# A change to a kernel

A Trainium2 kernel in raw Bass. Each change is traced through the code before it is run; then its result is given, and at the end why.

## The inputs

From the reference program:

~~~python
D_MODEL = 1024
BATCH = 1
SEQ = 256
DEPTH = 1
GRID_W = 64
CTX_LEN = 256
RMS_EPS = 1e-6
N_MOD = 6
NA_HEADS = 8
NA_HEAD_DIM = 64
NA_WIDTH = NA_HEADS * NA_HEAD_DIM
WIN_ROWS = 8
WIN_COLS = 16
NA_QCB = 16
NA_KCB = 32
HG_HEADS = 4
HG_DK = 128
HG_DV = 128
HG_KEY_WIDTH = HG_HEADS * HG_DK
HG_WIDTH = HG_HEADS * HG_DV
HG_CHUNK = 64
GQA_Q_HEADS = 8
GQA_KV_HEADS = 2
GQA_HEAD_DIM = 64
GQA_Q_WIDTH = GQA_Q_HEADS * GQA_HEAD_DIM
GQA_KV_WIDTH = GQA_KV_HEADS * GQA_HEAD_DIM
GQA_BLOCK = 128
ROPE_THETA = 10000.0
N_BRANCHES = 3
BRANCH_W = 512
N_GROUPS = 4
EXPERTS_PER_GROUP = 4
N_EXPERTS = N_GROUPS * EXPERTS_PER_GROUP
TOP_K = 2
EXPERT_HIDDEN = 512
IN_SPLITS = (NA_WIDTH, NA_WIDTH, NA_WIDTH,
             HG_KEY_WIDTH, HG_KEY_WIDTH, HG_KEY_WIDTH, HG_WIDTH, HG_WIDTH,
             GQA_Q_WIDTH, GQA_KV_WIDTH, GQA_KV_WIDTH,
             D_MODEL, D_MODEL, D_MODEL)
kernel_name = 'hybrid_na_hgrn2_gqa_hmoe_dit'
_drawn_inputs = setup_inputs
def setup_inputs(seed: int = 0) -> dict:
    key = jax.random.key(seed)
    ks = iter(jax.random.split(key, 32))
    d = D_MODEL
    def nrm(shape, s):
        return jax.random.normal(next(ks), shape, jnp.float32) * s
    return {
        'x': nrm((BATCH, SEQ, d), 1.0),
        'c': nrm((BATCH, d), 1.0),
        'ctx': nrm((BATCH, CTX_LEN, d), 1.0),
        'c_ctx': nrm((d,), 1.0),
        'w_ada': nrm((DEPTH, d, N_MOD * d), 0.5 * d ** -0.5),
        'b_ada': nrm((DEPTH, N_MOD * d), 0.02),
        'g_mix': 1.0 + nrm((DEPTH, d), 0.1),
        'g_ffn': 1.0 + nrm((DEPTH, d), 0.1),
        'w_in': nrm((DEPTH, d, IN_COLS), d ** -0.5),
        'na_rpb': nrm((DEPTH, NA_HEADS, 2 * WIN_ROWS - 1, 2 * WIN_COLS - 1), 0.1),
        'hg_lb_logits': nrm((DEPTH, 2, HG_KEY_WIDTH), 1.0),
        'hg_norm_g': 1.0 + nrm((DEPTH, HG_DV), 0.1),
        'gqa_qnorm_g': 1.0 + nrm((DEPTH, GQA_HEAD_DIM), 0.1),
        'gqa_knorm_g': 1.0 + nrm((DEPTH, GQA_HEAD_DIM), 0.1),
        'w_branch': nrm((DEPTH, N_BRANCHES, BRANCH_W, d), BRANCH_W ** -0.5),
        'w_out': nrm((DEPTH, d, d), d ** -0.5),
        'w_group_router': nrm((DEPTH, d, N_GROUPS), d ** -0.5),
        'b_group_router': nrm((DEPTH, N_GROUPS), 0.01),
        'w_expert_router': nrm((DEPTH, d, N_EXPERTS), d ** -0.5),
        'b_expert_router': nrm((DEPTH, N_EXPERTS), 0.01),
        'w_exp_gate': nrm((DEPTH, N_EXPERTS, d, EXPERT_HIDDEN), d ** -0.5),
        'w_exp_up': nrm((DEPTH, N_EXPERTS, d, EXPERT_HIDDEN), d ** -0.5),
        'w_exp_down': nrm((DEPTH, N_EXPERTS, EXPERT_HIDDEN, d), EXPERT_HIDDEN ** -0.5),
        'g_final': 1.0 + nrm((d,), 0.1),
    }
def setup_inputs(seed=0):
    import zlib
    import numpy as np
    out = dict(_drawn_inputs(seed))
    spreads = {}
    factors = {'b_ada': 3.642,
     'g_mix': 2.972,
     'na_rpb': 8.0,
     'hg_norm_g': 4.031,
     'gqa_qnorm_g': 8.0,
     'gqa_knorm_g': 8.0,
     'b_group_router': 53.874,
     'b_expert_router': 64.0,
     'g_ffn': 4.481}
    for name, (base, spread) in spreads.items():
        noise = np.random.default_rng([zlib.crc32(name.encode()), seed]).standard_normal(out[name].shape)
        drawn = base * np.exp(spread * noise) if base else spread * noise
        out[name] = jnp.asarray(drawn.astype(out[name].dtype))
    for name, factor in factors.items():
        out[name] = (out[name] * factor).astype(out[name].dtype)
    return out
~~~

## The kernel

This version passes the check below. Parts that the changes do not touch are left out, as marked.

~~~python
import numpy as np
import concourse.bass as bass
from concourse import mybir
from concourse.alu_op_type import AluOpType as ALU
from contextlib import ExitStack
F32 = mybir.dt.float32
I32 = mybir.dt.int32
I8 = mybir.dt.int8
ACT = mybir.ActivationFunctionType
AX = mybir.AxisListType
P = 128
D = 1024
KD = D // P
L = 256
NT = L // P
GRID = 64
ROWS = L // GRID
WR, WC = 8, 16
HD = 64
NH = 8
HGH = 4
NE = 16
NG = 4
EPG = NE // NG
EH = 512
KH = EH // P
BW = NH * HD
CAP = 64
PAIRS = NE // 2
MAXPASS = L // CAP
EPS = 1e-6
QSCALE = HD ** -0.5
NEG = -1e30
RB = ROWS + 2
ROUTES = NG + NE
FRONT = ["ff", "fb", "hq", "hg", "hi", "nk", "nq", "nv", "gq", "gkv"]
# ... lines 37 to 47 stand in the diff
MIX_K = KD // MIXES
def taken(n):
# ... lines 50 to 60 left out
FILLS = [f for g in FRONT if g[:3] != "out" for f in group_fills(g)]
FILLS += [(f"out{i}", t, "dve") for t in range(NT) for i in range(2)]
PBANKS = 3
WARM = (7, 4, 1, 3)
BANK_OF = [7 if f[:2] == ("ff", 3) else n % PBANKS for n, f in enumerate(FILLS)]
ROW_GROUPS = (4, 5, 10, 11)
POOLED = (6, 7, 8, 9, 4, 5, 10, 11)
# ... lines 68 to 76 left out
UNITS = [(k, t, c) for k in ("na", "gq") for t in range(NT) for c in range(4)]
# ... lines 78 to 88 left out
def ada_in_step(i):
    return [POOLED[i]] if 0 <= i < LOOP_SUMS else []
# ... lines 91 to 95 left out
def shared_no(name, i=0):
    return SHARED.index((name, i))
# ... lines 98 to 104 stand in the diff
        shared = banks[3:5]
        score = banks[5:7]
        pv_bank = banks[7]
        route_bank = (banks[7], banks[6])
        def at(start, *dims):
            n = int(np.prod(dims))
            v = sb[:, start:start + n]
            if len(dims) == 2:
                v = v.rearrange("p (a b) -> p a b", b=dims[1])
            if len(dims) == 3:
                v = v.rearrange("p (a b c) -> p a b c", b=dims[1], c=dims[2])
            return v
        slot = [at(i * SLOT, SLOT) for i in range(9)]
# ... lines 118 to 142 left out
        C0 = F0 + 8192
# ... lines 144 to 147 left out
        x_nat = at(C0 + 2048, NT, D)
# ... lines 149 to 156 left out
        h_sb = at(C0, KD, P)
        g_last = at(C0 + 4096, D)
        he = at(C0 + 5120, EH)
        sl = at(C0 + 5632, EH)
        heT = at(C0 + 6656, KH, P)
        y_sb = at(C0 + 7168, D)
        S0 = at(C0 + 7168, 8, P)
        row2 = at(C0 + 7168, D)
        bT = at(C0 + 8192, 4, L)
        na_q = at(C0 + 9216, 4, L)
        aT = na_q
        slot.append(at(C0 + 8192, SLOT))
        gq = at(C0 + 10240, NT, 512)
        gqT = at(C0 + 11264, 4, L)
# ... lines 171 to 178 stand in the diff
        def keep(n, *dims):
            v = at(pos[0], *dims) if dims else at(pos[0], n)
            pos[0] += n
            assert pos[0] <= TOTAL, pos[0]
            return v
        small = keep(SMALL)
        def sm(name):
# ... lines 186 to 191 stand in the diff
        lower, span = keep(8), keep(8)
# ... lines 193 to 200 stand in the diff
        zeros = at(C0 + 512, 256)
        ones_now = at(C0 + 768, P)
        r_all = keep(2 * ROUTES, NT, ROUTES)
        r_gm, r_gs, r_sm = keep(2), keep(2), keep(2)
        r_m1, r_m2, r_w1, r_w2, r_d = keep(2), keep(2), keep(2), keep(2), keep(2)
        r_shift, r_const = keep(KD * ROUTES, KD, ROUTES), keep(ROUTES)
        x1_part, x1_bias = keep(4), keep(2)
        r_t, r_sel, r_eg = keep(8, NT, NG), keep(8, NT, NG), keep(8, NT, NG)
        r_em, r_et = keep(32, NT, NE), keep(32, NT, NE)
        oh1, oh2 = keep(32, NT, NE), keep(32, NT, NE)
        member, comb, posm = keep(32, NT, NE), keep(32, NT, NE), keep(32, NT, NE)
        count, over = keep(1), keep(3)
# ... lines 213 to 227 stand in the diff
        masks = ctx.enter_context(nc.sbuf_tensor("masks", [P, LEVELS - 1, P], I8))
        passes = ctx.enter_context(nc.sbuf_tensor("passes", [1, 1], I32))
        def sem(name):
            return ctx.enter_context(nc.semaphore(name))
# ... lines 232 to 238 left out
        w_in_ = [sem(f"weights_in{i}") for i in range(SLOTS)]
        w_used = sem("weights_used")
        ada_in, ada_part_used, ada_summed = [sem("ada_in0"), sem("ada_in1")], sem("ada_part_used"), sem("ada_summed")
# ... lines 242 to 252 left out
        g_sum, g_root, g_rec, gqa_ready = sem("g_sum"), sem("g_root"), sem("g_rec"), sem("gqa_ready")
# ... lines 254 to 259 left out
        x1_ready, x1_sum, x1_root, xn_ready = sem("x1_ready"), sem("x1_sum"), sem("x1_root"), sem("xn_ready")
        x1_bias_ready, x1_rec = sem("x1_bias_ready"), sem("x1_rec")
        xT_ready = sem("xT_ready")
# ... lines 263 to 266 left out
        choice_ready = sem("choice_ready")
        token_of_ready, token_sum, token_rows_ready = sem("token_of_ready"), sem("token_sum"), sem("token_rows_ready")
# ... lines 269 to 276 stand in the diff
        he_ready, turned, heT_ready = sem("he_ready"), sem("hidden_turned"), sem("heT_ready")
        down_ready, y_out = sem("down_ready"), sem("y_out")
# ... lines 279 to 287 left out
            eng.wait_ge(out_by[who], count_)
        def ada_place(g):
# ... lines 290 to 295 stand in the diff
            return v[:, :, :, 0, :].rearrange("p s b m -> p b s m")
        @block.sync
        def _(sp):
# ... lines 299 to 324 stand in the diff
                sp.dma_start(ada_mix[g].rearrange("p a b -> p (a b)"), d["ada_mix"][g, :, :]).then_inc(mix_in[g], 16)
                cols = slice(1024 * g, 1024 * g + 1024)
                sp.dma_start(slot[0][:, cols], d["front_w"][0, :, cols]).then_inc(ff_in[g], 16)
# ... lines 328 to 330 left out
            for n, name in enumerate(FRONT):
                if name == "ff":
                    continue
                if earlier(n):
# ... lines 335 to 344 stand in the diff
                if name == "hq":
# ... lines 346 to 351 left out
                if name in PARTS_AFTER:
                    for q in range(PARTS * PARTS_AFTER.index(name), PARTS * PARTS_AFTER.index(name) + PARTS):
                        if q > 1:
                            sp.wait_ge(ada_part_used, q - 1)
                        sp.dma_start(ada_part[q % 2], d["ada_w"][q, :, :]).then_inc(ada_in[q % 2], 16)
                if name == "gate2":
                    sp.wait_ge(b_ready, 1)
                    sp.dma_start(b_rows, d["b_rows"][:, 0:2, :]).then_inc(brow_in, 16)
                    sp.dma_start(row5.rearrange("p (a b) -> p a b", a=2), d["b_rows"][:, 2:4, :]).then_inc(row5_in, 16)
# ... lines 361 to 383 stand in the diff
                with sp.Fori(1, n_pass) as p:
                    with sp.Fori(0, PAIRS) as j:
# ... lines 386 to 392 stand in the diff
                    sp.wait_ge(fin_by["act" if i == 0 else "dve"], t + 1)
                    sp.dma_start(d["out"][t * P:t * P + P, cols], normed[:, t, cols]).then_inc(stored, 16)
            sp.wait_ge(stored, 16 * 2 * NT)
        @block.gpsimd
        def _(pool):
# ... lines 398 to 406 left out
                pool.tensor_tensor(c_, sm("cos"), gn, ALU.mult)
# ... lines 408 to 410 left out
            for q in range(PARTS * len(POOLED)):
# ... lines 412 to 426 left out
                if q % PARTS == PARTS - 1:
                    pool.sem_inc(ada_summed, 1)
# ... lines 429 to 450 left out
            pool.tensor_tensor(kx, kx, gk, ALU.mult).then_inc(gqa_ready, 1)
# ... lines 452 to 457 left out
            pool.wait_ge(up_ready, LAST)
            pool.wait_ge(y_stored, 16 * LAST)
            for q in range(2 * NT):
                pool.dma_start(y_back[:, q, :], d["y_rows"][q * P:q * P + P, :]).then_inc(y_in[q], 16)
            pool.nop()
        @block.scalar
        def _(act):
            act.dma_start(cvec, d["cvec"]).then_inc(c_in, 16)
            act.dma_start(small[:, 0:SMALL_FIRST], d["small_w"][:, 0:SMALL_FIRST]).then_inc(first_in, 16)
            for k in range(0, KD, 2):
                act.wait_ge(x_in[k // 2], 16)
                act.activation(sq[:, k, :], hT[:, k, :], ACT.Square).then_inc(sq_by["act"], 1)
# ... lines 470 to 475 left out
            act.activation(rstd_row, pv_bank[:, :], ACT.Sqrt, bias=sm("eps"), scale=1.0 / D).then_inc(rms_root, 1)
            for g in range(MIXES):
# ... lines 478 to 480 left out
                act.activation(ada_rows[:, g % 2, :], score[g % 2][:, :], ACT.Copy).then_inc(mix_out, 1)
            act.wait_ge(lb_in, 1)
            act.activation(lb_e, lb_e, ACT.Exp).then_inc(lb_ready, 1)
            def fill(n):
# ... lines 485 to 496 left out
                elif name == "hi":
                    act.activation(v_hg[:, i, :], ps[:, :], ACT.Copy).then_inc(done, 1)
                elif name == "nk":
                    act.activation(na_k[:, i, :], ps[:, :], ACT.Copy).then_inc(done, 1)
                elif name == "nq":
                    act.activation(na_q[:, 2 * i:2 * i + 2, :], two, ACT.Copy, scale=QSCALE).then_inc(done, 1)
                elif name == "nv":
                    if i == 0:
                        act.wait_ge(silu_hg, 2)
                    act.activation(na_v[:, i, :], ps[:, :], ACT.Copy).then_inc(done, 1)
                elif name == "gq":
                    act.activation(gq[:, i, :], ps[:, :], ACT.Copy).then_inc(done, 1)
                elif name == "gkv":
                    act.activation(gkv[:, 2 * i:2 * i + 2, :], two, ACT.Copy).then_inc(done, 1)
                elif name[:4] == "gate":
# ... lines 512 to 514 left out
                    act.activation(gates[:, c:c + 2, :], two, ACT.Copy).then_inc(done, 1)
            def level_keys(v):
# ... lines 517 to 519 left out
                act.activation(dst, two_halves(A0 + 7168, 3 * HALF, m, HALF), ACT.Copy).then_inc(k_level_ready, 1)
# ... lines 521 to 530 left out
            act.activation(o_tmp, o_sb, ACT.Square).then_inc(o_sq, 1)
            fill(fill_no("nv", 3))
            for i in range(2):
                act.wait_ge(shared_ready, shared_no("osq", i) + 1)
                act.activation(o_tmp[:, 2 * i:2 * i + 2, :],
                               shared[shared_no("osq", i) % 2][:, :].rearrange("p (a b) -> p a b", a=2),
                               ACT.Sqrt, bias=sm("eps"), scale=1.0 / P).then_inc(shared_out, 1)
            for i in range(STEPS):
                for e in range(2):
# ... lines 540 to 542 left out
                    act.activation(probs[:, e, :], score[e][:, :], ACT.Exp, bias=nmax[:, 2 * i + e:2 * i + e + 1],
                                   accum_out=sums[:, 2 * i + e:2 * i + e + 1]).then_inc(exp_ready, 1)
                for n in FILLER_AT[i]:
                    fill(n)
                if i == G_STEP:
                    act.wait_ge(g_sum, 1)
                    act.activation(g_ms, g_ms, ACT.Sqrt, bias=sm("eps"), scale=1.0 / HD).then_inc(g_root, 1)
# ... lines 550 to 553 left out
            act.activation(stat[:, 4:5], sm("eps"), ACT.Sqrt)
            for t in range(NT):
                for i in range(2):
                    u = 2 * t + i
                    cols = slice(512 * i, 512 * i + 512)
                    if u == 3:
                        act.wait_ge(xT_ready, 3)
# ... lines 561 to 567 stand in the diff
                        act.activation(x1_bias[:, t:t + 1], x1_part[:, u:u + 1], ACT.Identity, bias=sm("eps"),
                                       scale=1.0 / D).then_inc(x1_bias_ready, 1)
                act.wait_ge(x1_bias_ready, t + 1)
# ... lines 571 to 577 stand in the diff
            act.activation(r_eg, r_eg, ACT.Exp).then_inc(gexp_out, 1)
            act.wait_ge(gexp_in, 2)
            act.activation(r_d, r_d, ACT.Exp).then_inc(gexp_out, 1)
            def pair(n):
                act.wait_ge(gate_ready, n + 1)
                act.wait_ge(he_ready, n)
                act.activation(sl, banks[2][:, :], ACT.Silu).then_inc(silu_ready, 1)
                act.wait_ge(turned, n + 1)
                act.wait_ge(down_ready, 2 * n)
                act.activation(heT, banks[6][:, :].rearrange("p (a b) -> p a b", b=P), ACT.Copy).then_inc(heT_ready, 1)
            for n in range(PAIRS):
                pair(n)
            act.wait_ge(passes_ready, 2)
# ... lines 591 to 597 stand in the diff
                    with act.Fori(0, PAIRS) as j:
                        pair(p * PAIRS + j)
                act.wait_ge(later_passes, 1)
            act.activation(stat[:, 5:6], sm("eps"), ACT.Sqrt)
# ... lines 602 to 605 left out
            act.activation(fin_bias, fin_part[:, 0:NT], ACT.Identity, bias=sm("eps"), scale=1.0 / D)\
               .then_inc(fin_bias_ready, 1)
            for t in range(NT):
# ... lines 609 to 612 left out
                act.activation(stat[:, 2 + t:3 + t], fin_part[:, NT + t:NT + t + 1], ACT.Sqrt, bias=fin_bias[:, t:t + 1],
                               scale=1.0 / D).then_inc(fin_root, 1)
# ... lines 615 to 620 left out
        def _(pe):
            def take_slot(n):
                pe.wait_ge(w_in_[SLOT_OF[n]], 16 * len([m for m in earlier(n) + [n] if m]))
# ... lines 624 to 718 left out
            def outputs():
                pe.wait_ge(xy_ready, LEVELS + 2)
                pe.wait_ge(shared_out, shared_no("lev8", 1) + 1)
                for i in range(2):
                    ps = take_shared(shared_no("o", i))
                    for hh in range(2):
                        h = 2 * i + hh
                        for t in range(NT):
                            o = ps[:, hh * L + t * P:hh * L + (t + 1) * P]
                            cols = slice(h * P, (h + 1) * P)
# ... lines 729 to 740 left out
            def turn_gqa():
                pe.wait_ge(gqa_ready, 1)
# ... lines 743 to 753 left out
            def ada_turn(g):
                pe.wait_ge(ada_summed, POOLED.index(g) + 1)
# ... lines 756 to 763 left out
            def scores(i):
                kind, t, c = UNITS[i]
# ... lines 766 to 779 left out
            def values(i):
                kind, t, c = UNITS[i]
# ... lines 782 to 890 left out
            def turn_tokens(t, h):
                pe.wait_ge(x1_ready, 2 * t + h + 1)
# ... lines 893 to 899 left out
                ins.then_inc(xT_ready, 1)
# ... lines 901 to 927 left out
            for i, g in enumerate(POOLED[LOOP_SUMS:]):
                pe.wait_ge(ada_summed, LOOP_SUMS + i + 1)
                pe.matmul(banks[4 + i][:, :], ones, ada_sum[g], start=True, stop=True).then_inc(row5_ready, 1)
# ... lines 931 to 937 left out
            pe.wait_ge(xn_ready, NT)
            def gather(n, S, halves=range(2)):
                if 0 in halves:
                    pe.wait_ge(cut_ready, n + 1)
                    pe.wait_ge(h_out, 2 * n)
# ... lines 943 to 949 stand in the diff
                pe.wait_ge(token_of_ready, 1)
                if n:
                    pe.wait_ge(token_rows_ready, 2 * n)
                for t in range(NT):
# ... lines 954 to 1004 stand in the diff
                for t in range(NT):
                    ins = pe.transpose(banks[7][:, t * P:(t + 1) * P], SW_now[:, t, :], ident)
                ins.then_inc(turn_ready, 1)
            def scatter(n, halves=range(2)):
                pe.wait_ge(cutT_ready, n - (LAST - 1))
                for i in halves:
                    pe.wait_ge(y_out, 2 * n + (i + 1))
                    for t in range(NT):
                        pe.matmul(banks[(0, 1, 7, 2)[2 * i + t]][:, :], ST_now[:, t, :], y_sb[:, i * 512:(i + 1) * 512],
# ... lines 1014 to 1021 stand in the diff
                    gather(n + 1, S_now[(n + 1) % 2], (0,))
                if n == LAST:
                    turn_weighted(n)
                turn_hidden(n)
                if n < LAST:
                    gather(n + 1, S_now[(n + 1) % 2], (1,))
# ... lines 1028 to 1035 stand in the diff
            with pe.If(n_pass > 1):
                with pe.Fori(1, n_pass) as p:
                    with pe.Fori(0, PAIRS) as j:
                        n = p * PAIRS + j
# ... lines 1040 to 1052 stand in the diff
        def _(dve):
            steps = [0]
# ... lines 1055 to 1068 left out
            def add_ada(g):
# ... lines 1070 to 1077 left out
                else:
                    parts, dst = ps[:, :].rearrange("p (c q) -> p c q", c=4), mod[:, 4 * g:4 * g + 4, 0]
                    dve.tensor_reduce(dst, parts, AX.X, ALU.add).then_inc(shared_out, 1)
            b_ada = sm("b_ada")
            dve.wait_ge(first_in, 16)
            for g in range(MIXES):
# ... lines 1084 to 1086 left out
                parts = shared_wait(shared_no("mix", g))[:, :].rearrange("p (c q s) -> p c s q", c=4, q=4)[:, :, 0:2, :]
# ... lines 1088 to 1199 left out
            def o_reciprocal(i):
                dve.wait_ge(shared_out, shared_no("osq", i) + 1)
                half = o_tmp[:, 2 * i:2 * i + 2, :]
                dve.reciprocal(half, half).then_inc(o_rec, 1)
# ... lines 1204 to 1212 left out
            def gqa_squares():
# ... lines 1214 to 1218 left out
                dve.tensor_reduce(g_ms, g_sq.rearrange("p (a b) -> p a b", b=HD), AX.X, ALU.add).then_inc(g_sum, 1)
# ... lines 1220 to 1223 left out
            def maxima(i):
                kind, t, c = UNITS[i]
# ... lines 1226 to 1268 left out
            dve.wait_ge(shared_out, shared_no("ada", POOLED[LOOP_SUMS - 1]) + 1)
# ... lines 1270 to 1277 left out
            dve_out = out_by["dve"]
            for n in range(fill_no("br0"), fill_no("out0")):
# ... lines 1280 to 1286 left out
                if b == 0:
                    dve.tensor_tensor(y, ps, g, ALU.mult).then_inc(dve_out, 1)
                else:
                    link(dve.tensor_tensor(g, ps, g, ALU.mult))
                    dve.wait_ge(dve_out, 4 * (b - 1) + i + 1)
                    dve.tensor_tensor(y, y, g, ALU.add).then_inc(dve_out, 1)
            dve.wait_ge(shift_sum, 1)
            link(dve.tensor_reduce(r_const, pv_bank[:, 64:64 + KD * ROUTES].rearrange("p (k n) -> p n k", k=KD), AX.X, ALU.add))
            dve.tensor_tensor(r_const, r_const, sm("router_b"), ALU.add).then_inc(const_ready, 1)
            dve.wait_ge(xnat_in, 16)
            def residual(n):
# ... lines 1298 to 1326 stand in the diff
            logits(0)
# ... lines 1328 to 1398 left out
            def modulate(n):
                dve.wait_ge(up_ready, n)
                for i in range(2):
                    dve.wait_ge(gather_ready, 2 * n + (i + 1))
                    for c in range(4):
                        k = 4 * i + c
                        ins = dve.tensor_scalar(h_sb[:, k, :], banks[i][:, c * P:(c + 1) * P], A_ffn[:, k:k + 1],
                                                mod[:, 3 * KD + k, 0:1], ALU.mult, ALU.add)
                    ins.then_inc(h_out, 1)
            def gated(n):
                dve.wait_ge(silu_ready, n + 1)
                dve.wait_ge(up_ready, n + 1)
                dve.wait_ge(turned, n)
                dve.tensor_tensor(he, sl, banks[3][:, :], ALU.mult).then_inc(he_ready, 1)
            def turned_out(n):
                dve.wait_ge(turn_ready, n - (LAST - 1))
# ... lines 1415 to 1426 stand in the diff
                dve.wait_ge(token_sum, n + 1)
                for e in range(2):
                    part = slice(e * CAP, (e + 1) * CAP)
                    dve.tensor_scalar(token_rows[part, n:n + 1], banks[7][part, 384 + 2 * n + e:385 + 2 * n + e], 1024.0, None,
                                      ALU.add).then_inc(token_rows_ready, 1)
            def experts_out(n, halves=range(2)):
                if isinstance(n, int):
                    dve.wait_ge(y_stored, 16 * n)
                for i in halves:
                    dve.wait_ge(down_ready, 2 * n + (i + 1))
                    cols = slice(512 * i, 512 * i + 512)
                    dve.tensor_tensor(y_sb[:, cols], banks[4 + i][:, :], row5[:, cols], ALU.mult).then_inc(y_out, 1)
            def gathered_back(rows):
                for q in rows:
                    dve.wait_ge(y_in[q], 16)
# ... lines 1442 to 1449 stand in the diff
            modulate(0)
# ... lines 1451 to 1456 left out
            for i in range(2):
                dve.wait_ge(row5_ready, i + 1)
                part = row5[:, 512 * i:512 * i + 512]
                dve.tensor_tensor(part, part, banks[4 + i][:, :], ALU.add).then_inc(row5_out, 1)
            dve.wait_ge(row5_out, 2)
            gated(0)
            for n in range(1, LAST + 1):
# ... lines 1464 to 1467 left out
                if n + 1 < PAIRS:
                    select(S_now[(n + 1) % 2], n + 1)
                else:
# ... lines 1471 to 1476 stand in the diff
            experts_out(LAST, (0,))
            gathered_back((2 * NT - 1,))
            scattered(LAST, (0,))
# ... lines 1480 to 1482 left out
            experts_out(LAST, (1,))
            scattered(LAST, (1,))
            with dve.If(n_pass > 1):
                with dve.Fori(1, n_pass) as p:
                    dve.drain()
                    dve.tensor_scalar(posm, posm, -float(CAP), None, ALU.add)
                    dve.drain()
# ... lines 1490 to 1498 left out
                dve.drain()
                dve.sem_inc(later_passes, 1)
                scaled_tokens()
                dve.drain()
            dve.drain()
            dve.sem_inc(xg_ready, NT)
            for t in range(NT):
# ... lines 1506 to 1512 stand in the diff
for _name, *_dims in (("ident", P), ("eps", 1), ("b_ada", 48), ("g_mix", KD),
                      ("ones", P), ("upto", P), ("iota", CAP), ("limits", MAXPASS - 1),
                      ("rank", NE), ("first_slot", NE), ("token", NT), ("g_ffn", KD), ("lb", 8), ("hg_g", 1),
                      ("gqn", HD), ("gqn_swapped", HD), ("gkn", HD), ("gkn_swapped", HD),
                      ("router_b", ROUTES), ("router", KD, 32), ("cos", NT, HD), ("sin", NT, HD)):
    SM[_name] = (SMALL, _dims)
    SMALL += int(np.prod(_dims))
SMALL_FIRST = SM["ones"][0]
def columns(v):
    return v.reshape(-1, P).T
def shape_constants():
# ... lines 1524 to 1527 left out
    pos = np.stack([t // GRID, t % GRID], axis=-1).astype(f)
# ... lines 1529 to 1531 left out
    cos = np.concatenate([np.cos(ang)] * 2, axis=-1).reshape(NT, P, HD).transpose(1, 0, 2)
# ... lines 1533 to 1556 left out
    for half in range(2):
# ... lines 1558 to 1568 left out
def kernel(**inputs):
# ... lines 1570 to 1583 left out
    gate = weight_slots(part["gate"])
# ... lines 1585 to 1620 left out
    arrays = {
# ... lines 1622 to 1630 left out
        "g_last": np.tile(a["g_final"], (P, 1)),
# ... lines 1632 to 1640 left out
~~~

## The check

Each version is built for the chip and then run in the instruction-level simulator with its race detector on. The run must end, and the outputs must be finite and agree with the reference within bounds. A version can fail by a data race, a semaphore race, a deadlock, NaN or inf, wrong values, a read of memory that it has not written, or a refusal by the build. The simulator fills memory that was never written with NaN and refuses most reads of bytes that still belong to an earlier tile.

## Change 1, to the kernel above

~~~diff
--- before.py
+++ after.py
@@ -37,11 +37,13 @@
 FRONT += [f"gate{i}" for i in range(6)]
 FRONT += ["br0", "br1", "br2", "out0", "out1"]
 FSLOTS = 3
-SLOTS = 10
+SLOTS = 11
 SLOT = 4096
-RING = ((3, 4), (5, 6), (7, 0), (8, 9), (1, 2))
+RING = (3, 4, 5, 6, 7, 0, 9, 8, 1, 2, 10)
+PASS_SLOTS = ((3, 4), (5, 6), (1, 2))
 LAST = PAIRS - 1
 STORED = LAST * P
+HALVES = 6 * PAIRS
 SLOT_OF = [n % FSLOTS for n in range(len(FRONT))]
 USES = [len([n for n in range(1, len(FRONT)) if SLOT_OF[n] == s]) for s in range(FSLOTS)]
 MIXES = 4
@@ -98,7 +100,7 @@
 def build(nc, d):
     ctx = ExitStack()
     with ctx:
-        TOTAL = 55557
+        TOTAL = 56327
         sb = ctx.enter_context(nc.sbuf_tensor("sb", [P, TOTAL], F32))
         banks = [ctx.enter_context(nc.psum_tensor(f"bank{i}", [P, 512], F32)) for i in range(8)]
         proj = banks[0:3]
@@ -171,8 +173,9 @@
         cT = gqT
         gkT = at(C0 + 12288, 512)
         S_now = [at(C0 + 12288 + 256 * i, NT, P) for i in range(2)]
-        normed, xg, sq_out = at(2 * SLOT, NT, D), at(2 * SLOT + 2048, NT, 512), (at(2 * SLOT + 3072, 1024), slot[8][:, 0:1024])
-        y_back = at(SLOT, 2 * NT, D)
+        normed, xg, sq_out = at(0, NT, D), at(2048, NT, 512), (at(3072, 1024), slot[9][:, 2048:3072])
+        y_back = at(7 * SLOT, 2 * NT, D)
+        acc = at(C0 + 8192, NT, D)
         E0 = C0 + 12800
         consts = {}
         pos = [E0]
@@ -186,6 +189,10 @@
             o, dims = SM[name]
             return small[:, o:o + int(np.prod(dims))] if len(dims) == 1 else at(E0 + o, *dims)
         ident, ones, slots_iota = sm("ident"), sm("ones"), sm("iota")
+        qcos, qsin = keep(128, NT, HD), keep(128, NT, HD)
+        kcos, ksin = keep(128, NT, HD), keep(128, NT, HD)
+        keep(SLOT // 2 - 6 * NT * HD)
+        tail_half = at(E0 + SM["cos"][0], SLOT // 2)
         cvec = keep(KD * 32, KD, 32)
         mod = keep(96, 48, 2)
         A_mix, A_ffn = keep(16, KD, 2), keep(8)
@@ -193,8 +200,6 @@
         lb_e, lb_p = keep(8), keep(8)
         warm = keep(1)
         g_ms = keep(24)
-        qcos, qsin = keep(128, NT, HD), keep(128, NT, HD)
-        kcos, ksin = keep(128, NT, HD), keep(128, NT, HD)
         nmax = keep(32)
         sums = keep(32)
         stat = keep(8)
@@ -213,15 +218,18 @@
         passes_f = keep(1)
         slot_of, slot_ok = keep(32, NT, NE), keep(4)
         slot_at, slot_w = keep(4), keep(4)
-        xn = keep(NT * D, NT, D)
-        SW_now, ST_now = keep(NT * P, NT, P), keep(NT * P, NT, P)
+        SW_now, ST_now = at(C0 + 6144, NT, P), at(C0 + 6144 + NT * P, NT, P)
+        x1_inv = keep(2)
+        spare = keep(NT * D, NT, D)
         xT = [[at(C0 + 6144, 4, P), at(C0 + 6656, 4, P)],
-              [at(C0 + 12288, 4, P), sb[:, pos[0] - 2 * NT * P:pos[0]].rearrange("p (a b) -> p a b", b=P)]]
-        ada_part = [xn[:, i, :] for i in range(2)]
+              [at(C0 + 12288, 4, P), at(C0 + 5120, 4, P)]]
+        ada_part = [spare[:, i, :] for i in range(2)]
         ada_sum = {g: at(F0 + 4096 + 512 * i, 512) for i, g in enumerate(ROW_GROUPS)}
         ada_sum.update({10: at(C0, 512), 11: at(C0 + 512, 512)})
         ada_sum.update({6: at(C0 + 11264, 512), 7: at(C0 + 11776, 512), 8: at(C0 + 12288, 512),
-                        9: sb[:, pos[0] - 2 * NT * P:pos[0]]})
+                        9: tail_half[:, 768:1280]})
+        half = [[s[:, 0:2048], s[:, 2048:4096]] for s in slot]
+        half.append([spare.rearrange("p t d -> p (t d)"), tail_half])
         fin_part, fin_bias = keep(4), keep(2)
         token_rows = ctx.enter_context(nc.sbuf_tensor("token_rows", [P, LAST], I32))
         token_of = keep(NT * NE, NT, NE)
@@ -269,8 +277,7 @@
         rows_cleared = sem("rows_cleared")
         cut_ready = sem("cut_for_gather")
         weighted, turn_ready, cutT_ready = sem("weighted_slots"), sem("slots_turned"), sem("cut_for_scatter")
-        w_in_late = [sem(f"weights_in_late{i}") for i in range(SLOTS)]
-        half_used = sem("half_used")
+        first_blocks_used, half_used = sem("first_blocks_used"), sem("half_used")
         y_stored, y_in = sem("y_stored"), [sem(f"y_in{i}") for i in range(2 * NT)]
         gather_ready, h_out = sem("gather_ready"), sem("h_out")
         gate_ready, up_ready, silu_ready = sem("gate_ready"), sem("up_ready"), sem("silu_ready")
@@ -290,6 +297,11 @@
             return ada_sum[g]
         def slot_value(s):
             return 16 * USES[s] if s < FSLOTS else 0
+        def pieces(q):
+            return 2 if q == len(RING) else 1
+        def landed(q):
+            r = q % len(RING)
+            return slot_value(RING[r]) + 16 * sum(2 * pieces(o) for o in range(r, q + 1, len(RING)))
         def two_halves(start, apart, m, n):
             v = sb[:, start:start + 2 * (m + apart)].rearrange("p (s x) -> p s x", s=2)
             v = v[:, :, 0:n].rearrange("p s (b two m) -> p s b two m", two=2, m=m)
@@ -299,26 +311,23 @@
             def load(s, row):
                 sp.dma_start(slot[s], d["expert_w"][bass.ds(row, 1), :, :].rearrange("a p n -> p (a n)")
                              if not isinstance(row, int) else d["expert_w"][row, :, :]).then_inc(w_in_[s], 16)
-            def load_half(s, row, h):
-                cols = slice(2048 * h, 2048 * h + 2048)
-                sp.dma_start(slot[s][:, cols], d["expert_w"][row, :, cols]).then_inc((w_in_, w_in_late)[h][s], 16)
-            def wait_half_used(m, h):
-                n, kind = m // 3, m % 3
+            def load_half(q, e, blocks=range(4)):
+                n, kind, h = q // 6, q // 2 % 3, q % 2
+                s = RING[q % len(RING)]
+                a, b = 512 * blocks[0], 512 * (blocks[-1] + 1)
+                sp.dma_start(half[s][e][:, a:b], d["expert_w"][6 * n + 3 * e + kind, :, 2048 * h + a:2048 * h + b])\
+                  .then_inc(w_in_[s], 16)
+            def wait_half_used(q):
+                n, kind, h = q // 6, q // 2 % 3, q % 2
                 if kind == 2:
                     sp.wait_ge(down_ready, 2 * n + h + 1)
                 elif h == 0:
                     sp.wait_ge(half_used, 2 * n + kind + 1)
                 else:
                     sp.wait_ge((gate_ready, up_ready)[kind], n + 1)
-            def load_pair(m):
-                for h in range(2):
-                    if m >= 5:
-                        wait_half_used(m - 5, h)
-                    for e in range(2):
-                        load_half(RING[m % 5][e], m // 3 * 6 + 3 * e + m % 3, h)
-            def load_both(s, row):
-                load_half(s, row, 0)
-                load_half(s, row, 1)
+            def load_both(q):
+                for e in range(2):
+                    load_half(q, e)
             for i in range(4):
                 sp.dma_start(hT[:, 2 * i:2 * i + 2, :], d["xcT"][:, 2 * i:2 * i + 2, :]).then_inc(x_in[i], 16)
             for g in range(MIXES):
@@ -335,10 +344,12 @@
                     sp.wait_ge(w_used, taken(earlier(n)[-1]))
                 if name == "gate5":
                     sp.wait_ge(pv_out, 2)
-                    load_both(3, 0)
-                    load_half(4, 3, 0)
+                    load_both(0)
+                    load_half(1, 0)
                     sp.wait_ge(shared_out, shared_no("ada", POOLED[LOOP_SUMS - 1]) + 1)
-                    load_half(7, 2, 0)
+                    load_half(4, 0)
+                    sp.wait_ge(gqa_ready, 1)
+                    load_half(10, 1)
                 cols = SLOT // 2 if name == "gkv" else SLOT
                 s = SLOT_OF[n]
                 sp.dma_start(slot[s][:, 0:cols], d["front_w"][n, :, 0:cols]).then_inc(w_in_[s], 16)
@@ -361,23 +372,35 @@
                     sp.dma_start(x_nat, d["x_nat"]).then_inc(xnat_in, 16)
             sp.wait_ge(shared_out, shared_no("pT", 2 * STEPS - 1) + 1)
             sp.wait_ge(pv_out, 4)
-            load_half(4, 3, 1)
+            load_half(1, 1)
             sp.wait_ge(w_used, taken(FRONT.index("gate5")))
-            load_pair(1)
+            load_both(2)
+            load_both(3)
             sp.wait_ge(shared_out, shared_no("ada", POOLED[LOOP_SUMS - 1]) + 1)
             sp.wait_ge(out_by["dve"], 4)
-            load_half(7, 2, 1)
+            load_half(4, 1)
             sp.wait_ge(w_used, taken(FRONT.index("br2")))
-            load_both(0, 5)
-            load_both(9, 9)
+            load_both(5)
+            load_both(6)
             sp.wait_ge(out_by["dve"], 12)
-            load_both(8, 6)
+            load_both(7)
             sp.wait_ge(w_used, taken(FRONT.index("out0")))
-            load_both(1, 7)
+            load_both(8)
             sp.wait_ge(w_used, taken(FRONT.index("out1")))
-            load_both(2, 10)
-            for m in range(5, 3 * PAIRS):
-                load_pair(m)
+            load_both(9)
+            sp.wait_ge(ada_summed, len(POOLED))
+            sp.wait_ge(x1_sum, 2 * NT)
+            load_half(10, 0)
+            for p in range(2):
+                if p == 0:
+                    sp.wait_ge(first_blocks_used, 1)
+                else:
+                    wait_half_used(0)
+                for e in range(2):
+                    load_half(len(RING), e, range(2 * p, 2 * p + 2))
+            for q in range(len(RING) + 1, HALVES):
+                wait_half_used(q - len(RING))
+                load_both(q)
             sp.wait_ge(passes_ready, 2)
             n_pass = sp.value_load(passes[0:1, 0:1], min_val=1, max_val=MAXPASS)
             with sp.If(n_pass > 1):
@@ -386,7 +409,7 @@
                         sp.wait_ge(down_ready, (p * PAIRS + j) * 2)
                         for m in range(3):
                             for e in range(2):
-                                load(RING[m][e], j * 6 + (3 * e + m))
+                                load(PASS_SLOTS[m][e], j * 6 + (3 * e + m))
             for i in (1, 0):
                 for t in range(NT):
                     cols = slice(512 * i, 512 * i + 512)
@@ -561,7 +584,7 @@
                         act.activation(xT[1][0].rearrange("p a b -> p (a b)"), shared[0][:, :], ACT.Copy)\
                            .then_inc(xT_out["act"], 1)
                     act.wait_ge(x1_ready, u + 1)
-                    act.activation(xn[:, t, cols], x_nat[:, t, cols], ACT.Square, accum_out=x1_part[:, u:u + 1])\
+                    act.activation(spare[:, t, cols], x_nat[:, t, cols], ACT.Square, accum_out=x1_part[:, u:u + 1])\
                        .then_inc(x1_sum, 1)
                     act.wait_ge(x1_sum, u + 1)
                     if i == 0:
@@ -571,7 +594,8 @@
                 act.activation(stat[:, t:t + 1], x1_part[:, u:u + 1], ACT.Sqrt, bias=x1_bias[:, t:t + 1],
                                scale=1.0 / D).then_inc(x1_root, 1)
             act.wait_ge(x1_rec, NT)
-            act.activation(xn[:, 1, :], x_nat[:, 1, :], ACT.Copy, scale=stat[:, 1:2]).then_inc(xn_ready, 1)
+            act.wait_ge(xT_ready, 2 * NT)
+            act.activation(x_nat[:, 1, :], x_nat[:, 1, :], ACT.Copy, scale=x1_inv[:, 1:2]).then_inc(xn_ready, 1)
             act.wait_ge(router_ready, NT)
             act.dma_start(g_last, d["g_last"]).then_inc(glast_in, 16)
             act.wait_ge(gexp_in, 1)
@@ -591,7 +615,7 @@
             n_pass = act.value_load(passes[0:1, 0:1], min_val=1, max_val=MAXPASS)
             def squares(t, i):
                 u = 2 * i + t
-                return act.activation(sq_out[i][:, 512 * t:512 * t + 512], x_nat[:, t, 512 * i:512 * i + 512], ACT.Square,
+                return act.activation(sq_out[i][:, 512 * t:512 * t + 512], acc[:, t, 512 * i:512 * i + 512], ACT.Square,
                                       accum_out=fin_part[:, u:u + 1])
             with act.If(n_pass > 1):
                 with act.Fori(1, n_pass) as p:
@@ -943,7 +967,7 @@
                 for i in halves:
                     for c in range(4):
                         for t in range(NT):
-                            ins = pe.matmul(banks[i][:, c * P:(c + 1) * P], xn[:, t, (4 * i + c) * P:(4 * i + c + 1) * P],
+                            ins = pe.matmul(banks[i][:, c * P:(c + 1) * P], x_nat[:, t, (4 * i + c) * P:(4 * i + c + 1) * P],
                                             S[:, t, :], start=(t == 0), stop=(t == NT - 1))
                     ins.then_inc(gather_ready, 1)
             def tokens_of_slots(n, S):
@@ -954,51 +978,52 @@
                     ins = pe.matmul(banks[7][:, 384 + 2 * n:386 + 2 * n], S[:, t, :], token_of[:, t, 2 * n:2 * n + 2],
                                     start=(t == 0), stop=(t == NT - 1))
                 ins.then_inc(token_sum, 1)
-            def take_half(m, h):
-                for s in RING[m % 5]:
-                    if h == 0:
-                        pe.wait_ge(w_in_[s], slot_value(s) + 16 * (m // 5 + 1))
-                    else:
-                        pe.wait_ge(w_in_late[s], 16 * (m // 5 + 1))
-            def retake(r, n):
-                for s in RING[r]:
-                    pe.wait_ge(w_in_[s], slot_value(s) + 16 * (5 - LAST) + n * 16)
+            def ring(q):
+                return lambda k, e: half[RING[(q + k // 4) % len(RING)]][e][:, k % 4 * 512:k % 4 * 512 + 512]
+            def whole(m, o=0):
+                return lambda k, e: slot[PASS_SLOTS[m][e]][:, o + k * 512:o + (k + 1) * 512]
+            def take_half(q):
+                pe.wait_ge(w_in_[RING[q % len(RING)]], landed(q))
+            def retake(m, n):
+                for s in PASS_SLOTS[m]:
+                    q = [o for o in range(HALVES) if RING[o % len(RING)] == s][-1]
+                    pe.wait_ge(w_in_[s], landed(q) - 16 * LAST + n * 16)
             def stay_warm(n):
                 for _ in range(n):
                     pe.matmul(banks[1][:, :], ident, small[:, 0:512], start=True, stop=True)
-            def two_experts(bank, pair_, parts, lhsT, o=0, m=None, n=None):
+            def two_experts(bank, weights_at, parts, lhsT, q=None, n=None):
                 for k in range(parts):
-                    if m is not None and k % 4 == 0:
-                        if m == 3 * LAST + 1:
+                    if q is not None and k % 4 == 0:
+                        if q == 6 * LAST + 2:
                             stay_warm(1)
-                        take_half(m, k // 4)
+                        take_half(q + k // 4)
                     if n is not None and k % 4 == 0:
                         pe.wait_ge(h_out, 2 * n + (k // 4 + 1))
                     for e in range(2):
-                        ins = pe.matmul(bank[e * CAP:(e + 1) * CAP, :], lhsT[:, k, e * CAP:(e + 1) * CAP],
-                                        slot[pair_[e]][:, o + k * 512:o + (k + 1) * 512],
+                        ins = pe.matmul(bank[e * CAP:(e + 1) * CAP, :], lhsT[:, k, e * CAP:(e + 1) * CAP], weights_at(k, e),
                                         start=(k == 0), stop=(k == parts - 1))
-                    if m is not None and k == 3:
+                    if q == 0 and k == 1:
+                        ins.then_inc(first_blocks_used, 1)
+                    if q is not None and parts == KD and k == 3:
                         ins.then_inc(half_used, 1)
                 return ins
-            def gate(n, pair_, m=None):
+            def gate(n, weights_at, q=None):
                 pe.wait_ge(silu_ready, n)
-                two_experts(banks[2], pair_, KD, h_sb, m=m, n=n).then_inc(gate_ready, 1)
-            def up(n, pair_, m=None):
+                two_experts(banks[2], weights_at, KD, h_sb, q=q, n=n).then_inc(gate_ready, 1)
+            def up(n, weights_at, q=None):
                 pe.wait_ge(he_ready, n)
-                two_experts(banks[3], pair_, KD, h_sb, m=m).then_inc(up_ready, 1)
+                two_experts(banks[3], weights_at, KD, h_sb, q=q).then_inc(up_ready, 1)
             def turn_hidden(n):
                 pe.wait_ge(he_ready, n + 1)
                 pe.wait_ge(heT_ready, n)
                 for k in range(KH):
                     ins = pe.transpose(banks[6][:, k * P:(k + 1) * P], he[:, k * P:(k + 1) * P], ident)
                 ins.then_inc(turned, 1)
-            def down(n, pair_, halves=range(2)):
-                if 0 in halves:
+            def down(n, i, weights_at, q=None):
+                if i == 0:
                     pe.wait_ge(heT_ready, n + 1)
                     pe.wait_ge(y_out, 2 * n)
-                for i in halves:
-                    two_experts(banks[4 + i], pair_, KH, heT, 2048 * i).then_inc(down_ready, 1)
+                two_experts(banks[4 + i], weights_at, KH, heT, q=q).then_inc(down_ready, 1)
             def turn_weighted(n):
                 pe.wait_ge(weighted, n - (LAST - 1))
                 pe.wait_ge(cutT_ready, n - LAST)
@@ -1014,8 +1039,8 @@
                                   start=True, stop=True).then_inc(scat_ready, 1)
             gather(0, S_now[0])
             for n in range(PAIRS):
-                gate(n, RING[3 * n % 5], 3 * n)
-                up(n, RING[(3 * n + 1) % 5], 3 * n + 1)
+                gate(n, ring(6 * n), 6 * n)
+                up(n, ring(6 * n + 2), 6 * n + 2)
                 if n < LAST:
                     tokens_of_slots(n, S_now[n % 2])
                 if n < LAST:
@@ -1028,8 +1053,7 @@
                 for i in range(2):
                     if n == LAST and i == 0:
                         stay_warm(2)
-                    take_half(3 * n + 2, i)
-                    down(n, RING[(3 * n + 2) % 5], (i,))
+                    down(n, i, ring(6 * n + 4 + i), 6 * n + 4 + i)
                     if n == LAST:
                         scatter(n, (i,))
             n_pass = pe.value_load(passes[0:1, 0:1], min_val=1, max_val=MAXPASS)
@@ -1040,13 +1064,14 @@
                         pe.wait_ge(scat_out, (n - LAST) * 4)
                         gather(n, S_now[0])
                         retake(0, n)
-                        gate(n, RING[0])
+                        gate(n, whole(0))
                         retake(1, n)
-                        up(n, RING[1])
+                        up(n, whole(1))
                         turn_weighted(n)
                         turn_hidden(n)
                         retake(2, n)
-                        down(n, RING[2])
+                        for i in range(2):
+                            down(n, i, whole(2, 2048 * i))
                         scatter(n)
             pe.nop()
         @block.vector
@@ -1298,29 +1323,29 @@
                 i, t = int(FILLS[n][0][3]), FILLS[n][1]
                 cols = slice(512 * i, 512 * i + 512)
                 dve.wait_ge(fill_ready, n + 1)
-                dve.tensor_tensor(xn[:, t, cols], banks[BANK_OF[n]][:, :], row2[:, cols], ALU.mult).then_inc(dve_out, 1)
+                dve.tensor_tensor(spare[:, t, cols], banks[BANK_OF[n]][:, :], row2[:, cols], ALU.mult).then_inc(dve_out, 1)
                 dve.wait_ge(dve_out, emptied(n)[1])
-                dve.tensor_tensor(x_nat[:, t, cols], x_nat[:, t, cols], xn[:, t, cols], ALU.add).then_inc(x1_ready, 1)
+                dve.tensor_tensor(x_nat[:, t, cols], x_nat[:, t, cols], spare[:, t, cols], ALU.add).then_inc(x1_ready, 1)
             def tokens_out(t, h):
                 dve.wait_ge(xT_ready, 2 * t + h + 1)
                 dve.tensor_copy(xT[t][h].rearrange("p a b -> p (a b)"), shared[h][:, :]).then_inc(xT_out["dve"], 1)
             def rstd(t):
                 dve.wait_ge(x1_root, t + 1)
-                dve.reciprocal(stat[:, t:t + 1], stat[:, t:t + 1]).then_inc(x1_rec, 1)
+                dve.reciprocal(x1_inv[:, t:t + 1], stat[:, t:t + 1]).then_inc(x1_rec, 1)
                 dve.wait_ge(x1_rec, t + 1)
             def logits(t):
                 dve.wait_ge(router_ready, t + 1)
                 return dve.scalar_tensor_tensor(out=r_all[:, t, :], in0=route_bank[t][:, 0:ROUTES],
-                                                scalar=stat[:, t:t + 1], in1=r_const, op0=ALU.mult, op1=ALU.add)
+                                                scalar=x1_inv[:, t:t + 1], in1=r_const, op0=ALU.mult, op1=ALU.add)
             first_out = fill_no("out0")
             residual(first_out)
             residual(first_out + 1)
             rstd(0)
-            dve.tensor_scalar(xn[:, 0, :], x_nat[:, 0, :], stat[:, 0:1], None, ALU.mult).then_inc(xn_ready, 1)
             residual(first_out + 2)
             tokens_out(0, 0)
             tokens_out(0, 1)
             residual(first_out + 3)
+            dve.tensor_scalar(x_nat[:, 0, :], x_nat[:, 0, :], x1_inv[:, 0:1], None, ALU.mult).then_inc(xn_ready, 1)
             tokens_out(1, 1)
             rstd(1)
             dve.wait_ge(const_ready, 1)
@@ -1415,12 +1440,12 @@
                 dve.tensor_copy(ST_now, banks[7][:, 0:NT * P].rearrange("p (t c) -> p t c", t=NT)).then_inc(cutT_ready, 1)
             def scaled_tokens():
                 for t in range(NT):
-                    ins = dve.tensor_tensor(xg[:, t, :], x_nat[:, t, 0:512], g_last[:, 0:512], ALU.mult)
+                    ins = dve.tensor_tensor(xg[:, t, :], acc[:, t, 0:512], g_last[:, 0:512], ALU.mult)
             def scattered(n, halves=range(2)):
                 for i in halves:
                     for t in range(NT):
                         dve.wait_ge(scat_ready, 4 * (n - LAST) + (2 * i + t + 1))
-                        y = x_nat[:, t, 512 * i:512 * i + 512]
+                        y = acc[:, t, 512 * i:512 * i + 512]
                         ins = dve.tensor_tensor(y, y, banks[(0, 1, 7, 2)[2 * i + t]][:, :], ALU.add)
                         ins.then_inc(scat_out, 1)
             def rows_of_tokens(n):
@@ -1442,8 +1467,8 @@
                     if q >= NT:
                         dve.drain()
                     t = q % NT
-                    dve.scalar_tensor_tensor(out=x_nat[:, t, :], in0=y_back[:, q, :], scalar=slot_w[:, q:q + 1],
-                                             in1=x_nat[:, t, :], op0=ALU.mult, op1=ALU.add)
+                    dve.scalar_tensor_tensor(out=acc[:, t, :], in0=y_back[:, q, :], scalar=slot_w[:, q:q + 1],
+                                             in1=acc[:, t, :], op0=ALU.mult, op1=ALU.add)
                 dve.drain()
             select(S_now[1], 1)
             weights()
@@ -1471,6 +1496,9 @@
                     weigh(S_now[n % 2], n, n)
                 experts_out(n - 1)
             n_pass = dve.value_load(passes[0:1, 0:1], min_val=1, max_val=MAXPASS)
+            for t in range(NT):
+                dve.tensor_scalar(acc[:, t, :], x_nat[:, t, :], stat[:, t:t + 1], None, ALU.mult)
+            dve.drain()
             gated(LAST)
             turned_out(LAST)
             gathered_back(range(2 * NT - 1))
@@ -1506,7 +1534,7 @@
                 dve.wait_ge(fin_root, t + 1)
                 dve.reciprocal(stat[:, 2 + t:3 + t], stat[:, 2 + t:3 + t]).then_inc(fin_rec, 1)
                 dve.wait_ge(fin_rec, t + 1)
-                dve.scalar_tensor_tensor(out=normed[:, t, 512:1024], in0=x_nat[:, t, 512:1024], scalar=stat[:, 2 + t:3 + t],
+                dve.scalar_tensor_tensor(out=normed[:, t, 512:1024], in0=acc[:, t, 512:1024], scalar=stat[:, 2 + t:3 + t],
                                          in1=g_last[:, 512:1024], op0=ALU.mult, op1=ALU.mult).then_inc(fin_by["dve"], 1)
 SM = {}
 SMALL = 0
~~~

### Trace

1. Hunks in order.
   - `RING` becomes 11 single slots, with `PASS_SLOTS` and `HALVES = 48`. `TOTAL` is 56327.
   - `normed`, `xg` and `sq_out[0]` move to slot 0, `sq_out[1]` to slot 9, `y_back` to slot 7. `acc` is new at C0+8192.
   - The rope tables move next to `small`. `tail_half` and filler are added.
   - `SW_now`/`ST_now` go to C0+6144. `x1_inv` and `spare` (old `xn`) appear. `xT[1][1]` and `ada_sum[9]` move. `half` is added.
   - `w_in_late` goes and `first_blocks_used` comes. `landed` and `pieces` give the new counts.
   - The sync loads are rewritten. ACT and DVE normalise `x_nat` in place. PE indexes weights by `ring`/`whole`. DVE rebuilds the residual in `acc`.

2. Space. Removed: 512 words for `SW_now`/`ST_now`. Added: `keep(SLOT // 2 - 6 * NT * HD)` = 2048-768 = 1280, and `x1_inv` = 2. The net is 770, and 55557+770 = 56327. In bytes, `sb` is 225308 of 229376 (224 KiB), leaving 4068. `passes` takes 4, `token_rows` 28, and `masks` 128 per level above the first. The assertion in `keep` matches the new total. The Trainium skill's SBUF page puts usable space near 208 KiB, but the passing 222228 bytes already exceed that, so that reserve is not what bounds this tensor. Closed, apart from the unprinted value of `LEVELS`.

3. Does `tail_half` cover only dead bytes? `cos` and `sin` end `SM`: 256 words. Four tables give 512 and the filler 1280: exactly 2048. `cvec` starts after it. `ada_sum[9]` is `[768:1280]`, inside the filler. `stay_warm` reads `small[:, 0:512]`; the entries before `cos` total over 1000 words, so it does not touch the weights.

4. `load_half(10, 1)` fills `tail_half` early. It follows the wait for `POOLED[LOOP_SUMS - 1]`. The two remaining sums feed `banks[4 + i]` with two `row5_ready` waits, so `LOOP_SUMS` is 6 and group 9 (index 3) has been read. The tables are read by the rope work before `gqa_ready`. Could the new wait deadlock? `gqa_ready` is raised after Pool's loop over all ada parts. If parts of groups 10 or 11 were issued only at or after `gate5`, sync would wait on itself. `PARTS_AFTER` is left out. PE's `turn_gqa` also waits on `gqa_ready` for attention's second half, and step 5's sum must precede the `gate5` load, so six groups load earlier. The printed lines show no cycle; two group positions stay unseen.

5. Early loads. q=0 fills slot 3; q=1 slot 4; q=2,3 slots 5,6; q=4 slot 7; q=5 slot 0; q=6 slot 9; q=7 slot 8; q=8,9 slots 1,2. `load_half(1, 0)` and `load_half(4, 0)` write the first 2048 words of slots 4 and 7, the same bytes as the removed loads after the same waits. Slots 0, 1, 2 follow `br2` (index 18), `out0` (19) and `out1` (20), their last front users.

6. `load_half(10, 0)` writes `spare`. `ada_summed >= 8` frees it from the parts. `x1_sum >= 4` follows all four ACT squares, each of which waits on the residual that read `spare`. Closed by `sp.wait_ge(x1_sum, 2 * NT)`.

7. Semaphore counts. q=0: `landed(0)` = 32, from two DMAs. q=11 uses slot 3 again in two pieces per expert: 32+64 = 96. The first pieces wait for `first_blocks_used`, raised at k=1, e=1; matmuls complete in order, so blocks 0 and 1 are read. PE had passed the 32 wait before that, so later increments cannot fill it. The second pieces wait for `half_used >= 1`. q=22 gives 128. For slot 0, `landed(5)` = 16*USES[0]+32. Each wait names every increment issued by then, so two DMAs sharing a semaphore cannot pass it short, which is the hazard the Trainium skill's DMA page describes.

8. Reuse. q=12 waits for q=1: `gate_ready >= 1`. q=21 waits for q=10 (n=1, down, h=0): `down_ready >= 3`. q=47 waits for q=36 (n=6, gate, h=0): `half_used >= 13`. `half_used` rises only where `parts == KD`, twice per pair, giving 2n+kind+1. No load waits for a matmul that needs it.

9. Weight indices. For gate n=1, q=6: k=0..3 reads slot 9, k=4..7 slot 8. The loader places row 6+3e, columns 0 and 2048, there. For down, q=10+i has `parts` 4 and source columns 2048*i. All match.

10. Extra passes. The first n is 8. `retake` waits `landed(last) - 112 + 128`, one 16 above the static total. The pass load adds 16 per slot. Slot 3's two-piece load is included in the sum. Closed.

11. In-place normalisation. DVE scales `x_nat[:, 0]` after `tokens_out(0, 1)` waited `xT_ready >= 2`, and `x1_root` implies the squares are done. `x1_inv` is awaited through `x1_rec`. ACT scales row 1 after `x1_rec >= 2` and `xT_ready >= 4`; the fourth transpose needs only `x1_ready` and a bank, not `xn_ready`. Gathers wait `xn_ready >= 2`. The routing logits use raw transposes times `x1_inv`, as the algebra needs.

12. `acc` = normalised x times `stat`, which now keeps the root; later ACT writes touch columns 2, 3 and 5. Does `acc` (C0+8192..10240) meet slot 9, expert 0? The last q there is 39 (n=6, up). DVE has run `experts_out(6)`, so `down_ready >= 14`, past it. q=50 does not exist. A drain precedes the accumulation, and `scattered`, `squares` and the final product all use `acc`.

13. Tail buffers. Slot 7's last q is 37 (n=6, gate); Pool waits `up_ready >= 7` before filling `y_back`. Slot 0's last is 38 (n=6, up), before `xg`. `sq_out[1]` lies over q=39's second expert. Pair 7 uses slots 2,10,3,4,5,6, and `PASS_SLOTS` omits 0, 7 and 9.

14. `SW_now`/`ST_now` lie on `xT[0][0]`, dead after routing and below `heT` at C0+6656. `xT[1][1]` lies on `he` (C0+5120), first written by `gated(0)` after routing. Its copy comes after the last `out` fill, so the projection inputs are dead. Some names between C0 and C0+8192 are left out; no printed live buffer overlaps.

15. No printed fault was found. The riskiest new access is the early overwrite of the rope tables through `tail_half`, closed by `sp.wait_ge(gqa_ready, 1)`. The residual doubt is that same wait's place against the unseen `PARTS_AFTER`, then an unseen overlay. The forecast is a pass.

Verdict before the run: it passes the check (chance of passing: 79 in 100).

### Result

The version passed the check. It also gave the right result on a Trainium2 chip.

## Why change 1 passed

A near version failed with a data race:

~~~text
RaceCondition: Single-core race (core 0)
READ(sb) without proper synchronization with prior op WRITE(sb) which is DVE instruction #488, but this READ is only synchronized with DVE instructions through #487.
Prior Instruction I-4444 : DVE TensorScalarPtr out=[dt.float32@sb_set+45056:[[56327, 128], [1, 1024]]] in=[dt.float32@sb_set+38912:[[56327, 128], [1, 1024]], dt.float32@sb_set+53300:[[56327, 128], [1, 1]]] op0=AluOpType.mult reverse0=False op1=AluOpType.bypass reverse1=False apply_transpose=False is_tensor_scalar_addr=False is_scalar_tensor_tensor=False is_tensor_tensor_scan=False negate_second_output=False 
[cut]
~~~

From that version to this one:

~~~diff
--- before.py
+++ after.py
@@ -1499,4 +1499,5 @@
             for t in range(NT):
                 dve.tensor_scalar(acc[:, t, :], x_nat[:, t, :], stat[:, t:t + 1], None, ALU.mult)
+            dve.drain()
             gated(LAST)
             turned_out(LAST)
~~~

The delicate place is the rebuild of the residual in `acc`. Vector writes `acc[:, t, :]` with `tensor_scalar`, and `gathered_back` soon reads it as `in1=acc[:, t, :]` on the same engine. Inside `gathered_back`, `if q >= NT: dve.drain()` guards only q = 2 and above, so q = 0 and q = 1 have no drain of their own. The `dve.drain()` directly after the new loop covers them.

The near version differs by that line alone. Its message names the writer: out at word 45056, in at 38912, 1024 elements. With `x_nat` at C0 + 2048, C0 is 36864 and 45056 is C0 + 8192, so this is `acc[:, 0, :]`, instruction #488. The reader is cut from the message; likely it is the q = 0 `scalar_tensor_tensor`. It was synchronised only through #487. The waits in `gated(LAST)`, `turned_out(LAST)` and on `y_in` do not cover #488.

The deciding rule is the message's: a same-engine read needs synchronisation with the earlier write. The Trainium skill's VectorE page likewise says that the per-op pipeline flush does not make such a read safe. It also says that one intervening Vector op removed the staleness measured, and printed ops do stand between. The checker is therefore stricter here, and the near version's effect on a chip is not run.

The trace in hindsight. The forecast was right. Step 12 decided it with "A drain precedes the accumulation", but it neither quoted the line nor noted that `gathered_back` has no drain for q = 0 and 1. Step 15 then ranked `tail_half` as the riskiest access, while the near run shows how thin the margin was at `acc`. The recounts hold, among them 56327 words, 225308 bytes, and counts of 32, 96 and 128 for slot 3. Step 4 rested on the left-out `PARTS_AFTER`; step 2 left `LEVELS` open, and step 14 left unprinted names open. The result settles that the build fits and that the check found no deadlock or overlay fault. The extra passes are settled only if the test's inputs reach them.

To carry over. When a residual is rebuilt in a new buffer and then accumulated on the same Vector queue, look for a drain or an awaited semaphore between the write and its first read, including the first trips that a conditional drain skips.
